# A change to a kernel

A Trainium2 kernel in raw Bass. Each change is traced through the code before it is run; then its result is given, and at the end why.

## The inputs

From the reference program:

~~~python
D_MODEL = 1024
BATCH = 1
SEQ = 256
DEPTH = 2
DEC_BATCH = 8
DEC_SEQ = 1
PAST_LEN = 1024
PAGE_SIZE = 128
PLE_DIM = 256
SSD_EXPAND = 2
SSD_D_INNER = SSD_EXPAND * D_MODEL
SSD_HEADDIM = 64
SSD_HEADS = SSD_D_INNER // SSD_HEADDIM
SSD_GROUPS = 4
SSD_HPG = SSD_HEADS // SSD_GROUPS
SSD_STATE = 128
SSD_CONV = 4
SSD_CHUNK = 128
SSD_CONV_DIM = SSD_D_INNER + 2 * SSD_GROUPS * SSD_STATE
SSD_IN_DIM = SSD_D_INNER + SSD_CONV_DIM + SSD_HEADS
NSA_HEADS = 16
NSA_KV_HEADS = 4
NSA_REP = NSA_HEADS // NSA_KV_HEADS
NSA_HEAD_DIM = D_MODEL // NSA_HEADS
NSA_BLOCK = 64
NSA_TOP_BLOCKS = 16
NSA_WINDOW = 512
NSA_QBLK = 16
NSA_KV_SLOTS = 4
NSA_IN_DIM = NSA_HEADS * NSA_HEAD_DIM + 6 * NSA_KV_HEADS * NSA_HEAD_DIM + 3 * NSA_HEADS
N_EXPERTS = 16
N_EXPERT_GROUPS = 4
EXPERTS_PER_GROUP = N_EXPERTS // N_EXPERT_GROUPS
MOE_TOP_K = 2
D_FF_EXPERT = 512
N_SSD_LAYERS = (DEPTH + 1) // 2
N_NSA_LAYERS = DEPTH // 2
DEEPNORM_ALPHA = (2.0 * DEPTH) ** 0.25
LN_EPS = 1e-5
~~~

The reference program's inputs, by name, type and shape:

~~~text
x_prompt: float32 [1, 256, 1024]
x_sample: float32 [8, 1, 1024]
state_ssm: float32 [1, 8, 32, 64, 128]
state_conv: float32 [1, 8, 3, 3072]
cache_kv: float32 [1, 80, 128, 4, 4, 64]
cache_win: float32 [1, 8, 512, 2, 4, 64]
page_table: int32 [8, 8]
p_prompt: float32 [2, 1, 256, 256]
p_sample: float32 [2, 8, 1, 256]
ssd_w_in: float32 [1, 1024, 5152]
ssd_conv_w: float32 [1, 4, 3072]
ssd_conv_b: float32 [1, 3072]
ssd_dt_bias: float32 [1, 32]
ssd_a_log: float32 [1, 32]
ssd_d: float32 [1, 32]
ssd_norm_g: float32 [1, 2048]
ssd_w_out: float32 [1, 2048, 1024]
nsa_w_in: float32 [1, 1024, 2608]
nsa_pos_w: float32 [1, 2, 64, 4]
nsa_w_out: float32 [1, 1024, 1024]
ln1_g: float32 [2, 1024]
ln1_b: float32 [2, 1024]
ln2_g: float32 [2, 1024]
ln2_b: float32 [2, 1024]
router_w: float32 [1024, 16]
router_bias: float32 [16]
moe_w_gate: float32 [2, 16, 1024, 512]
moe_w_up: float32 [2, 16, 1024, 512]
moe_w_down: float32 [2, 16, 512, 1024]
ple_proj: float32 [2, 256, 1024]
ple_gate: float32 [2, 1024, 1024]
~~~

## The kernel

This version passes the check below. Parts that the changes do not touch are left out, as marked.

~~~python
from contextlib import ExitStack
import numpy as np
import concourse.bass as bass
from concourse import mybir
F32 = mybir.dt.float32
I32 = mybir.dt.int32
ALU = mybir.AluOpType
ACT = mybir.ActivationFunctionType
AX = mybir.AxisListType
P = 128
D = 1024
KD = D // P
SEQ = 256
DB = 8
T = SEQ + DB
QT = SEQ // P
DI, HD, NH, NG, NS, NCONV = 2048, 64, 32, 4, 128, 4
CD = DI + 2 * NG * NS
JX = DI // P
JC = CD // P
AH, AKV, REP, BLK, WIN, PAST, PAGE = 16, 4, 4, 64, 512, 1024, 128
NPG = PAST // PAGE
NBP = PAST // BLK
# ... lines 24 to 26 left out
CH = 4096
# ... lines 28 to 30 left out
class Chain:
    def __init__(self, sem):
        self.sem, self.n = sem, 0
    def __call__(self, eng, ins):
        self.n += 1
        ins.then_inc(self.sem, 1)
        eng.wait_ge(self.sem, self.n)
def trunk(nc, I, O):
    root = ExitStack()
    with root:
        def sem(name):
            return root.enter_context(nc.semaphore(name))
# ... lines 43 to 46 left out
        ident = keep("ident", [P, P])
# ... lines 48 to 55 left out
        wb = keep("pos_softmax", [P, 4, BLK])
        wst = keep("pos_stat", [P, 4])
        kcd = keep("cmp_dec", [P, 4, DB, NBP])
        ptab = keep("page_table", [1, DB * NPG], I32)
        iotaT, tokid = keep("token_numbers", [P, T]), keep("token_ids", [P, 3])
        dve_step, act_step, pool_step = (Chain(sem(n)) for n in ("dve_step", "act_step", "pool_step"))
        ld_const, ld_u = sem("ld_const"), [sem(f"ld_unit{n}") for n in range(8)]
        ld_chunk = [sem("ld_chunk0"), sem("ld_chunk1")]
        chunk_count = [0, 0]
        stored = sem("stored")
        n_stored = [0]
        chunk = [ring[:, 1, c * CH:(c + 1) * CH] for c in range(3)]
        def load_chunk(sp, c, src):
            sp.dma_start(chunk[c][:, 0:src.shape[1]], src).then_inc(ld_chunk[c], 16)
        def store(eng, dst, src):
            n_stored[0] += 16
            eng.dma_start(dst, src).then_inc(stored, 16)
        proj_done, proj_taken = sem("proj_done"), sem("proj_taken")
        x_rows = [nc.dram_tensor(f"x_rows{L}", [T, D], F32, kind="Internal").ap() for L in range(2)]
        def load_unit(sp, L, n, dst):
# ... lines 76 to 82 stand in the diff
            return sp.value_load(ptab[0:1, i:i + 1], min_val=0, max_val=I["cmp_pages"].shape[0] - 1)
        def load_cmp(sp, b):
# ... lines 85 to 90 stand in the diff
        router_sems = [sem("r_" + n) for n in ("log", "sig", "turn", "gate", "rank", "slots", "xtr", "xtok", "idx", "tok", "rows", "got", "over", "row0", "row1")]
        ple_sems = [sem("e_" + n) for n in ("ld", "done", "sig", "out", "proj", "pre")]
        moe_sems = [sem("m_" + n) for n in ("gather", "packed", "gate_up", "silu", "hid", "turned", "ht", "down", "ys", "scatter", "acc")]
        over_sems = [[sem(f"over{L}_{n}") for n in ("ld", "dve", "pe", "act")] for L in range(2)]
# ... lines 95 to 98 left out
        with ExitStack() as ssd:
# ... lines 100 to 108 left out
            with ExitStack() as st:
# ... lines 110 to 118 left out
                NT = JC + 1
                taken = lambda m: 2 * (m + 1)
                nchunk = (NT + 3) // 4
                with nc.Block() as block:
                    @block.sync
                    def _(sp):
                        sp.dma_start(xT[:], I["xT"].rearrange("(k p) t -> p k t", p=P)).then_inc(ld_x, 16)
# ... lines 126 to 145 left out
                    def _(pe):
                        pe.wait_ge(ld_x, 16)
                        for m in range(NT):
# ... lines 149 to 153 left out
                            M = P if m < NT - 1 else NH
                            wc = chunk[s][:, 0:KD * (512 if m < NT - 1 else NH)].rearrange("p (k n) -> p k n", k=KD)
# ... lines 156 to 209 left out
            with ExitStack() as st:
# ... lines 211 to 246 left out
                with nc.Block() as block:
# ... lines 248 to 316 left out
                    def _(pe):
                        tr = nc.tensor.transpose
# ... lines 319 to 501 left out
            with ExitStack() as st:
# ... lines 503 to 505 left out
                o_done, o_taken, d0, t0 = proj_done, proj_taken, JC + 1, 2 * JC + 1
                base = [c * 16 for c in chunk_count]
                with nc.Block() as block:
# ... lines 509 to 524 left out
                    def _(pe):
# ... lines 526 to 531 left out
                        for m in range(KD):
# ... lines 533 to 537 left out
                            wc = chunk[c % 2].rearrange("p (k n) -> p k n", k=JX)
# ... lines 539 to 597 left out
        CAP = 64
        def tail(L, out=None):
            ld_p, e_done, e_sig, e_out, e_proj, e_pre = ple_sems
# ... lines 601 to 605 left out
            with ExitStack() as st:
# ... lines 607 to 655 left out
                with nc.Block() as block:
                    @block.sync
                    def _(sp):
                        sp.dma_start(pT, I["pT"][L].rearrange("(k p) t -> p k t", p=P)).then_inc(ld_p, 16)
                        sp.dma_start(wple, I["ple_proj"][L].rearrange("p (k n) -> p k n", k=2)).then_inc(ld_p, 16)
# ... lines 661 to 672 left out
                        def over_load(e):
                            sp.wait_ge(o_dve, NDV * e + 1)
                            for w, name in enumerate(("moe_w_gate", "moe_w_up", "moe_w_down")):
                                src = I[name][bass.ds(NE * L + e, 1)].rearrange("a p n -> (a p) n")
# ... lines 677 to 680 left out
                        overflow(sp, over_load)
                        if L == 0:
                            load_cmp(sp, 0)
# ... lines 684 to 692 stand in the diff
                                store(sp, out[:, m:m + 2, :], xT[:, m:m + 2, :])
                    @block.tensor
                    def _(pe):
                        tr, mm = nc.tensor.transpose, nc.tensor.matmul
# ... lines 697 to 776 left out
                        def turn(i):
                            pe.wait_ge(hid_ok, n1 + i + 1)
                            if i >= 1:
                                pe.wait_ge(acc_ok, n8 + 8 * (i - 1) + 5)
                            for f in range(NF):
                                last = tr(ob[0][:, f * P:(f + 1) * P], hid[:, f * P:(f + 1) * P], ident[:])
                            last.then_inc(turned, 1)
# ... lines 784 to 839 left out
                        for m in range(KD):
# ... lines 841 to 845 left out
                            wc = unit(n).rearrange("p (k n) -> p k n", k=KD)
# ... lines 847 to 852 left out
                    def _(act):
                        A_ = nc.scalar.activation
# ... lines 855 to 919 left out
                    def _(dve):
# ... lines 921 to 933 left out
                        i1 = V.tensor_tensor(e4, si, sj, ALU.is_equal)
# ... lines 935 to 960 left out
                        for q0, q1, n in ((0, 2, P), (2, 3, DB)):
                            pk = hb[0][0:n, q0 * NE:q1 * NE].rearrange("p (q e) -> p q e", e=NE)
                            i1 = V.tensor_tensor(slot[0:n, q0:q1, :], pk, insel[0:n, q0:q1, :], ALU.mult)
# ... lines 964 to 969 left out
                        def slot_gates(i, n, bank):
                            V.tensor_copy(idxi[:, i:i + n], bank[:, 0:17 * n].rearrange("p (i c) -> p i c", c=17)[:, :, 0]).then_inc(r_tok, 1)
                            V.tensor_copy(idxf[:, i:i + n], bank[:, 0:17 * n].rearrange("p (i c) -> p i c", c=17)[:, :, 0])
                            for h in range(2):
                                r, c = slice(64 * h, 64 * h + 64), 1 + 2 * i + h
                                src = bank[r, c:c + 1] if n == 1 else bank[r, 3:3 + 19 * n].rearrange("p (i c) -> p i c", c=19)[:, :, h]
                                i1 = V.tensor_copy(gcol[r, i:i + n], src)
                            dve_step(dve, i1)
                        onehot(0, 2)
                        for q0, q1, n in ((0, 2, P), (2, 3, DB)):
                            pk = hb[0][0:n, q0 * NE:q1 * NE].rearrange("p (q e) -> p q e", e=NE)
                            i1 = V.tensor_scalar(gover[0:n, q0:q1, :], pk, CAP + 0.5, None, ALU.is_gt)
# ... lines 982 to 992 left out
                        def add(i):
                            for d in range(KD):
# ... lines 995 to 997 left out
                                V.tensor_tensor(acc[:, d, :], acc[:, d, :], sc_bank[d % 4][:, 0:T], ALU.add).then_inc(acc_ok, 1)
                        for i in range(NP2):
# ... lines 1000 to 1006 left out
                            else:
                                dve.wait_ge(r_idx, 2 * L + 2)
                                slot_gates(1, NP2 - 1, ob[1])
                                for j in range(NP2):
                                    i1 = scatter_gates(j)
                                i1.then_inc(r_tok, 1)
# ... lines 1013 to 1015 left out
                        def over_add(e):
                            dve.wait_ge(o_dve, NDV * e + 1)
                            V.tensor_scalar(gox, gto[:], ident[0:NE, bass.ds(e, 1)], None, ALU.mult).then_inc(o_dve, 1)
# ... lines 1019 to 1023 left out
                            for d in range(KD):
                                dve.wait_ge(o_pe, NPE * e + NF + d + 2)
                                V.tensor_tensor(acc[:, d, :], acc[:, d, :], ob[0][:, 0:T], ALU.add).then_inc(o_dve, 1)
                        dve.wait_ge(acc_ok, n8 + 8 * NP2)
                        overflow(dve, over_add, zero_row, lambda: dve.wait_ge(o_dve, 1 + NDV * NE))
                        V.memset(cmax[:], 0.0).then_inc(r_over, 1)
                        ln_b.dve(dve)
                        for m in range(KD):
# ... lines 1032 to 1037 stand in the diff
                return nsa.enter_context(nc.sbuf_tensor(name, shape, dt))
            qT = sb("q_T", [P, KD, T])
            kvT = sb("kv_T", [P, KVT, T])
            oT = sb("o_T", [P, KD, T])
# ... lines 1042 to 1052 left out
            pc = sb("cmp_probs", [P, QT, AH, 4])
            pst = sb("cmp_stat", [P, QT, AH])
            pct = sb("cmp_probs_T", [4 * AH, SEQ])
# ... lines 1056 to 1063 left out
            ss, sw = sb("s_sel", [P, PAST + 1]), sb("s_win", [P, WIN + 1])
            sc, pcn, nb, tmp = sb("s_cmp", [P, NBP]), sb("p_cmp", [P, NBP]), sb("block_bias", [P, NBP]), sb("imp_tmp", [P, NBP])
            nmx, sums, rcp, ex_ = sb("d_negmax", [P, 3]), sb("d_sum", [P, 3]), sb("d_rcp", [P, 3]), sb("excluded", [P, 2])
            pnd = sb("p_new_diag", [P, 2, DB])
            ptd = sb("d_probs_T", [P, 12, P])
            k18 = sb("d_small_keys", [P, 2, DB, 2 + NBP])
            pcd, pnt = sb("d_pcmp_T", [NBP, P]), sb("d_pnew_T", [DB, 2, P])
            ctmp = ss[:, 0:4 * SEQ].rearrange("p (a t) -> p a t", a=4)
            qbd = chunk[2][:, 0:2 * DB * 144].rearrange("p (a c) -> p a c", a=2)
            od = chunk[2][:, 2 * DB * 144:2 * DB * 144 + 512]
# ... lines 1074 to 1088 stand in the diff
                sem("u_" + n) for n in ("score", "soft", "exp", "wgt", "scaled", "tr", "pts", "pv", "ot"))
            k18_ok, gl_ok, s_small, s_half, imp_in, imp_ok, imp_read, win_read, to_exp, exped, p_ok, t_ok, t_taken, o_head, o_turned = (
                sem("d_" + n) for n in ("k18", "gl", "s_small", "s_half", "imp_in", "imp", "imp_read", "win_read", "to_exp", "exped", "p", "t", "tk",
                                        "o_head", "o_turned"))
# ... lines 1093 to 1096 left out
            def load_kv(sp, j):
                s = KV_SLOT[j]
                for g in range(4):
                    if j < 4:
                        b, table, first = 2 * g + j % 2, "ksel_pages", 4 * (j // 2)
                    elif j < 6:
                        sp.dma_start(kv_buf[s][:, g * 1024:(g + 1) * 1024].rearrange("p (c t) -> p c t", c=2), I["kwin"][2 * g + j - 4]).then_inc(ld_kv[s], 16)
                        continue
                    elif (j - 6) % 3 == 2:
                        sp.dma_start(kv_buf[s][:, g * 1024:(g + 1) * 1024].rearrange("p (a c) -> p a c", a=4), I["vwin"][2 * g + (j - 6) // 3]).then_inc(ld_kv[s], 16)
                        continue
                    else:
                        b, table, first = 2 * g + (j - 6) // 3, "vsel_pages", 4 * ((j - 6) % 3)
                    pages = [page_number(sp, b * NPG + first + q) for q in range(4)]
                    for q in range(4):
                        src = I[table][bass.ds(pages[q], 1)].rearrange("a p c -> (a p) c")
                        sp.dma_start(kv_buf[s][:, (4 * g + q) * 256:(4 * g + q + 1) * 256], src).then_inc(ld_kv[s], 16)
# ... lines 1114 to 1119 stand in the diff
                    for b in range(3, DB):
                        sp.wait_ge(c_used, b - 2)
                        load_cmp(sp, b)
                    for j in range(3):
                        sp.wait_ge(c_used, 6 + j)
                        load_kv(sp, j)
                    sp.wait_ge(tile_done, d0 + 20)
                    load_kv(sp, 3)
                    sp.wait_ge(tile_done, d0 + 21)
# ... lines 1129 to 1149 stand in the diff
                        nc.gpsimd.tensor_scalar(s[:, 0:P], s[:, 0:P], wgt[:, u % 6, 0:1], None, ALU.mult).then_inc(scaled, 1)
                        nc.gpsimd.tensor_scalar(s[:, P:3 * P], s[:, P:3 * P], wgt[:, u % 6, 1:2], None, ALU.mult).then_inc(scaled, 1)
                @block.tensor
                def _(pe):
                    tr, mm = nc.tensor.transpose, nc.tensor.matmul
                    for m in range(NT):
                        c, s = m // 4, (m // 4) % 2
                        if m % 4 == 0:
                            pe.wait_ge(ld_chunk[s], n_base[s] + 16 * (c // 2 + 1))
                        if m >= 8:
                            pe.wait_ge(tile_taken, t0 + m - 7)
                        M = P if m < NT - 1 else 3 * AH
                        wc = chunk[s][:, 0:KD * (512 if m < NT - 1 else M)].rearrange("p (k n) -> p k n", k=KD)
# ... lines 1163 to 1165 left out
                    def score(pair):
                        i, kt = pair // 2, (K_WIN if pair % 2 else K_SEL) + pair // 8
                        if pair:
                            pe.wait_ge(soft_done, 4 * pair)
# ... lines 1170 to 1175 left out
                    def turn(u):
                        pe.wait_ge(scaled, 2 * u + 2)
                        if u >= 2:
                            pe.wait_ge(pts_ok, u - 1)
                        elif u == 0:
                            pe.wait_ge(vtok_ok, 2)
                        for a in range(3):
                            last = tr(pt[2 + u % 2][:, a * P:(a + 1) * P], sbuf[:, u % 6, a * P:(a + 1) * P], ident[:])
                        last.then_inc(tr_ok, 1)
                    def values(pair):
                        i, v = pair // 2, pair % 2
                        ob = pt[4 + i % 2]
                        if v == 0:
                            if i == 0:
                                pe.wait_ge(pct_ok, 3)
                            if i >= 2:
                                pe.wait_ge(ot_ok, i - 1)
                            mm(ob[:, 0:SEQ], vci[:, i, :], pct[:], start=True, stop=False, skip_group_check=True)
                        pe.wait_ge(pts_ok, 2 * pair + 2)
# ... lines 1195 to 1199 left out
                            mm(ob[64 * half:64 * half + 64, P:SEQ], vtok[:, 1, vw], pts[:, half, SEQ:3 * P], start=False, stop=v == 1,
                               skip_group_check=True).then_inc(pv_ok, 1)
                    def dec_keys(j):
                        t, a, s = j % 2, j // 2, KV_SLOT[j]
                        if j == 0:
                            pe.wait_ge(q_ok, 1)
                            pe.wait_ge(pct_ok, 2)
                        pe.wait_ge(ld_kv[s], kv_landed(j))
                        k5 = kv_buf[s].rearrange("p (g q c t) -> p g q c t", g=4, q=4, c=2)
                        for p in range(2):
                            for g in range(4):
                                q0 = (2 * g + t) * P + 32 * g
                                last = mm(dp[a][32 * g:32 * g + 32, :], qbd[:, p, q0:q0 + 32], k5[:, g, :, p, :], start=t == 0 and p == 0, stop=t == 1 and p == 1)
                        last.then_inc(kv_used, 1)
                    def dec_small():
                        pe.wait_ge(s_half, 1)
                        pe.wait_ge(k18_ok, 1)
                        for t in range(2):
                            for p in range(2):
                                for g in range(4):
                                    q0 = (2 * g + t) * P + 32 * g
                                    mm(dp[0][32 * g:32 * g + 32, 0:2 + NBP], qbd[:, p, q0:q0 + 32], k18[:, p, 2 * g + t, :], start=t == 0 and p == 0, stop=t == 1 and p == 1)
                        pe.wait_ge(gl_ok, 1)
                        mm(dp[0][:, 18:21], gl[:].rearrange("k b h -> k (b h)"), gsel[:], start=True, stop=True).then_inc(s_small, 1)
                    def dec_importance():
                        pe.wait_ge(imp_in, 1)
                        mm(dp[0][:, 32:32 + NBP], g4[:], pcn[:], start=True, stop=True).then_inc(imp_ok, 1)
                    def dec_window(j):
                        t, s = j - 4, KV_SLOT[j]
                        if j == 4:
                            pe.wait_ge(s_half, 2)
                        pe.wait_ge(ld_kv[s], kv_landed(j))
                        k4 = kv_buf[s].rearrange("p (g c t) -> p g c t", g=4, c=2)
                        for p in range(2):
                            for g in range(4):
                                q0 = (2 * g + t) * P + 32 * g
                                last = mm(dp[1][32 * g:32 * g + 32, :], qbd[:, p, q0:q0 + 32], k4[:, g, p, :], start=t == 0 and p == 0, stop=t == 1 and p == 1)
                        last.then_inc(kv_used, 1)
                    def turn_cmp_values(n):
                        if n == 0:
                            pe.wait_ge(imp_read, 1)
                        elif n == 1:
                            pe.wait_ge(win_read, 1)
                        else:
                            pe.wait_ge(t_taken, n - 1)
                        for b in range(2):
                            for p in range(2):
                                last = tr(dp[n % 2][0:NBP, (2 * b + p) * P:(2 * b + p + 1) * P], kcd[:, 2 + p, 2 * n + b, :], ident[:])
# ... lines 1248 to 1255 stand in the diff
                    def turn_small():
                        pe.wait_ge(t_taken, 6)
                        tr(dp[1][0:NBP, 0:P], sc[:], ident[:])
                        tr(dp[1][0:DB, P:2 * P], pnd[:, 0, :], ident[:])
                        tr(dp[1][0:DB, 2 * P:3 * P], pnd[:, 1, :], ident[:]).then_inc(t_ok, 1)
                    def dec_values(j):
                        t, r, s = (j - 6) // 3, (j - 6) % 3, KV_SLOT[j]
                        o = [dp[0][32 * g:32 * g + 32, t * 256:(t + 1) * 256] for g in range(4)]
                        if j == 6:
                            pe.wait_ge(t_taken, 8)
# ... lines 1266 to 1276 left out
                        last.then_inc(kv_used, 1)
# ... lines 1278 to 1305 left out
                    for i in range(KD):
                        if i == 4:
                            pe.wait_ge(vnew_ok, 1)
                        last = tr((pt[5], dp[1])[i // 4][0:64, (i % 4) * P:(i % 4 + 1) * P], vx[:, i * 64:(i + 1) * 64], ident[:])
                    last.then_inc(pre_tr, 1)
                    for pair in range(NU // 2):
                        if pair + 2 < NU // 2:
                            score(pair + 2)
                        if pair == 0:
                            pe.wait_ge(pc_ok, 1)
                            pe.wait_ge(gtok_ok, 1)
# ... lines 1317 to 1340 stand in the diff
                        if pair >= 1:
                            values(pair - 1)
                        if 12 <= pair <= 14:
                            dec_values(2 * pair - 17)
                        turn(2 * pair + 1)
# ... lines 1346 to 1348 left out
                def _(act):
                    A_ = nc.scalar.activation
                    for m in range(NT):
                        act.wait_ge(tile_done, d0 + m + 1)
                        if m < KD:
                            A_(qT[:, m, :], pb[m % 8][:, 0:T], ACT.Copy, scale=QS).then_inc(tile_taken, 1)
                        elif m < NT - 1:
                            A_(kvT[:, m - KD, :], pb[m % 8][:, 0:T], ACT.Copy).then_inc(tile_taken, 1)
                        else:
                            A_(gT_[:], pb[m % 8][0:3 * AH, 0:T], ACT.Sigmoid).then_inc(tile_taken, 1)
                        c = (m + 1) // 4 + 1
                        if (m + 1) % 4 == 0 and 2 <= c < nchunk:
                            load_chunk(act, c % 2, I["nsa_w_in"][c] if c < nchunk - 1 else I["nsa_w_gates"])
                    def exps(u):
                        act.wait_ge(soft_done, 2 * u + 2)
                        if u >= 6:
                            act.wait_ge(wgt_ok, u - 5)
# ... lines 1366 to 1381 stand in the diff
                        act.wait_ge(pre_tr, q + 1)
                        A_(vtok[:, q, :], pt[2 + q][:], ACT.Copy).then_inc(vtok_ok, 1)
                    act.wait_ge(cexp_in, 1)
                    A_(pc[:], pc[:], ACT.Exp).then_inc(cexp, 1)
                    exps(2)
                    exps(3)
# ... lines 1388 to 1408 stand in the diff
                @block.vector
# ... lines 1410 to 1427 stand in the diff
                    for p in range(2):
                        for half in range(2):
                            r = slice(64 * half, 64 * half + 64)
                            i1 = V.tensor_copy(qbd[r, p, :].rearrange("q (b c) -> q b c", c=144)[:, :, 8 * p + 4 * half:8 * p + 4 * half + 4],
                                               qT[r, 4 * p:4 * p + 4, SEQ:T].rearrange("q r b -> q b r"))
                    i1.then_inc(q_ok, 1)
                    dve.wait_ge(tile_taken, t0 + KD + 4)
                    for a in range(4):
                        i1 = V.tensor_tensor(ctmp[:, a, :].rearrange("p (n l) -> p n l", l=BLK), kvT[:, a, 0:SEQ].rearrange("p (n l) -> p n l", l=BLK),
                                             wb[:, a:a + 1, :].to_broadcast([P, 4, BLK]), ALU.mult)
                    dve_step(dve, i1)
                    V.tensor_reduce(kc[:].rearrange("p a n -> p (a n)"), ctmp[:].rearrange("p a (n l) -> p (a n) l", l=BLK), AX.X, ALU.add).then_inc(kc_ok, 1)
                    dve.wait_ge(kc_ok, 1)
                    for p in range(2):
                        for half in range(2):
                            r, base = slice(64 * half, 64 * half + 64), 288 * p + 16 * half
                            V.tensor_copy(kcx[r, p, half, :], kc[r, p, :])
                            i1 = V.tensor_copy(vx[r, base:base + 272].rearrange("q (r c) -> q r c", c=68)[:, :, 0:4],
                                               kc[r, 2 + p:3 + p, :].to_broadcast([64, 4, 4]))
                    i1.then_inc(kc_ok, 1)
                    compress(DB - 1)
                    dve.wait_ge(ld_nc, 16 * 11)
                    def soft(u):
# ... lines 1451 to 1456 left out
                        V.tensor_reduce(nm[:, u % 6, 0:1], s[:, 0:P], AX.X, ALU.max, negate=True).then_inc(soft_done, 1)
                        V.tensor_reduce(nm[:, u % 6, 1:2], s[:, P:3 * P], AX.X, ALU.max, negate=True).then_inc(soft_done, 1)
# ... lines 1459 to 1468 left out
                    def take_half(a):
                        dve.wait_ge(kv_used, 2 * a + 2)
                        V.tensor_tensor(ss[:, a * 512:(a + 1) * 512], dp[a][:], biasd[:, a * 512:(a + 1) * 512], ALU.add).then_inc(s_half, 1)
                    def cmp_scores():
# ... lines 1473 to 1477 left out
                        V.tensor_reduce(nmx[:, 0:1], sc[:], AX.X, ALU.max, negate=True).then_inc(to_exp, 1)
                    def cmp_probs():
                        dve.wait_ge(exped, 1)
                        dve_step(dve, V.reciprocal(rcp[:, 0:1], sums[:, 0:1]))
                        V.tensor_scalar(pcn[:], sc[:], rcp[:, 0:1], None, ALU.mult).then_inc(imp_in, 1)
                        dve.wait_ge(imp_in, 1)
                        V.tensor_scalar(sc[:], pcn[:], gd[:, 0:1], None, ALU.mult).then_inc(p_ok, 1)
                    def exclude():
                        dve.wait_ge(imp_ok, 1)
                        V.tensor_copy(tmp[:], dp[0][:, 32:32 + NBP]).then_inc(imp_read, 1)
                        dve.wait_ge(imp_read, 1)
                        dve_step(dve, V.tensor_reduce(ex_[:, 0:1], tmp[:, 1:NBP], AX.X, ALU.min))
                        dve_step(dve, V.tensor_scalar(nb[:], tmp[:], ex_[:, 0:1], None, ALU.is_equal))
                        dve_step(dve, V.tensor_tensor(nb[:], nb[:], idx[:], ALU.mult))
                        dve_step(dve, V.tensor_reduce(ex_[:, 1:2], nb[:, 1:NBP], AX.X, ALU.max))
                        dve_step(dve, V.tensor_scalar(nb[:], idx[:], ex_[:, 1:2], NEG, ALU.is_equal, ALU.mult))
                        s3 = ss[:, 0:PAST].rearrange("p (n l) -> p n l", l=BLK)
                        dve_step(dve, V.tensor_tensor(s3, s3, nb[:].unsqueeze(2).to_broadcast([P, NBP, BLK]), ALU.add))
                        V.tensor_reduce(nmx[:, 1:2], ss[:], AX.X, ALU.max, negate=True).then_inc(to_exp, 1)
                    def window_scores():
                        dve.wait_ge(kv_used, 6)
# ... lines 1499 to 1507 stand in the diff
                        V.tensor_scalar(pnd[:, v - 1, :], mb[:], x[:, x.shape[1] - 1:x.shape[1]], None, ALU.mult).then_inc(p_ok, 1)
                    soft(0)
                    soft(1)
                    dve.wait_ge(pre_tr, 3)
                    V.tensor_copy(gtok[:], dp[0][:, 0:96].rearrange("p (q c) -> p q c", q=QT)).then_inc(gtok_ok, 1)
                    dve.wait_ge(pre_tr, 4)
                    V.tensor_copy(vnew[:], dp[1][0:DB, :]).then_inc(vnew_ok, 1)
# ... lines 1515 to 1522 left out
                    V.tensor_tensor(f(pc), f(pc), bc, ALU.subtract).then_inc(cexp_in, 1)
# ... lines 1524 to 1530 left out
                    dve.wait_ge(gtok_ok, 1)
                    dve_step(dve, V.tensor_tensor(pst[:], pst[:], g3[:, :, :, 0], ALU.mult))
                    V.tensor_tensor(f(pc), f(pc), bc, ALU.mult).then_inc(pc_ok, 1)
# ... lines 1534 to 1536 left out
                    V.tensor_copy(vci[:, 0:4, :], pt[5][0:64, :].rearrange("p (i m) -> p i m", i=4)).then_inc(pct_ok, 1)
                    V.tensor_copy(vci[:, 4:8, :], dp[1][0:64, :].rearrange("p (i m) -> p i m", i=4)).then_inc(pct_ok, 1)
                    for u in range(NU):
                        if u + 4 < NU:
                            soft(u + 4)
                        if u == 0:
                            dve.wait_ge(pc_tr, 1)
                            V.tensor_copy(pct[:], dp[0][0:64, 0:SEQ]).then_inc(pct_ok, 1)
                        if u + 2 < NU:
                            scale(u + 2)
                        if u == 1:
                            for p in range(2):
                                V.tensor_copy(k18[:, p, :, 0:1], kvT[:, K_SEL + p, SEQ:T].unsqueeze(2))
                                V.tensor_copy(k18[:, p, :, 1:2], kvT[:, K_WIN + p, SEQ:T].unsqueeze(2))
                                i1 = V.tensor_copy(k18[:, p, :, 2:2 + NBP], kcd[:, p, :, :])
# ... lines 1552 to 1569 stand in the diff
                            V.tensor_copy(pnt[:], dp[1][0:DB, P:3 * P].rearrange("p (a c) -> p a c", a=2)).then_inc(t_taken, 1)
                        if u >= 7 and (u - 7) % 4 == 0:
                            out_tile((u - 7) // 4)
                    out_tile(KD - 1)
                    dve.wait_ge(o_turned, 1)
                    for p in range(2):
                        for half in range(2):
                            for t in range(2):
                                r, h0 = slice(64 * half, 64 * half + 64), 8 * p + 4 * half
                                V.tensor_copy(oT[r, 4 * p:4 * p + 4, SEQ:T].rearrange("q r (g t) -> q t g r", t=2)[:, t],
                                              dp[1][r, (2 * t + p) * P:(2 * t + p + 1) * P].rearrange("q (g x h) -> q x g h", x=2, h=AH)[:, t, :, h0:h0 + 4])
            chunk_count[0] += (nchunk + 1) // 2
# ... lines 1582 to 1597 stand in the diff
                @block.vector
                def _(dve):
                    for m in range(KD):
                        dve.wait_ge(o_done, d0 + m + 1)
# ... lines 1602 to 1610 stand in the diff
            def _(sp):
                sp.wait_ge(stored, n_stored[0])
def consts():
    c = {}
    r = np.arange(P)
    c["ident"] = np.eye(P, dtype=np.float32)
# ... lines 1617 to 1644 left out
def kernel(x_prompt, x_sample, state_ssm, state_conv, cache_kv, cache_win, page_table, p_prompt, p_sample,
# ... lines 1646 to 1694 left out
    I = {n: nc.dram_tensor("in_" + n, a.shape, mybir.dt.from_np(a.dtype), kind="ExternalInput").ap() for n, a in ins.items()}
# ... lines 1696 to 1709 left out
~~~

## The check

Each version is built for the chip and then run in the instruction-level simulator with its race detector on. The run must end, and the outputs must be finite and agree with the reference within bounds. A version can fail by a data race, a semaphore race, a deadlock, NaN or inf, wrong values, a read of memory that it has not written, or a refusal by the build. The simulator fills memory that was never written with NaN and refuses most reads of bytes that still belong to an earlier tile. The race detector takes semaphore waits and drains, with what follows from them, as order. Queue order serves between TensorE's matmuls and transposes, except in the row-tile case below; on another engine it does not order a compute instruction's write after an earlier compute instruction's read, whatever the distance. It also counts as data races, when nothing orders them, two engines on one PSUM bank and 32-partition quadrant, reads included; two matmuls from different row tiles of one tiling mode into one bank and quadrant; and two Pool instructions in which different Q7 cores both read or both write the same 16 partitions, the cores being counted from each operand's start partition. A wait on an engine's compute instruction covers its earlier compute instructions. Most reads of SBUF or PSUM bytes last written under another tensor's name are refused, padding included.

## Change 1, to the kernel above

~~~diff
--- before.py
+++ after.py
@@ -76,7 +76,7 @@
             i, r = n // 6, n % 6
             src = I[("moe_w_gate", "moe_w_up", "moe_w_down")[r // 2]][NE * L + 2 * i + r % 2] if i < NE // 2 else I["ple_gate"][2 * L + r]
             sp.dma_start(dst, src).then_inc(ld_u[n % 8], 16)
-        ld_cmp = [sem(f"ld_cmp{n}") for n in range(3)]
+        ld_cmp, c_used = [sem(f"ld_cmp{n}") for n in range(3)], sem("c_used")
         cmp_slot = lambda b: (b + 2) % 3
         cmp_buffer = lambda b: ring[:, 0, cmp_slot(b) * CH:(cmp_slot(b) + 1) * CH].rearrange("p (n c t) -> p n c t", n=NPG, c=4)
         def page_number(sp, i):
@@ -85,6 +85,12 @@
             pages = [page_number(sp, b * NPG + n) for n in range(NPG)]
             for n in range(NPG):
                 sp.dma_start(cmp_buffer(b)[:, n], I["cmp_pages"][bass.ds(pages[n], 1)].rearrange("a p c t -> (a p) c t")).then_inc(ld_cmp[cmp_slot(b)], 16)
+        def cmp_multiply(eng, b, a):
+            x = cmp_buffer(b)[:, :, a, :].rearrange("p n (c l) -> p n c l", l=BLK)
+            return eng.tensor_tensor(x, x, wb[:, a:a + 1, :].unsqueeze(1).to_broadcast([P, NPG, 2, BLK]), ALU.mult)
+        def cmp_sum(eng, b, a):
+            x = cmp_buffer(b)[:, :, a, :].rearrange("p n (c l) -> p n c l", l=BLK)
+            return eng.tensor_reduce(kcd[:, a, b, :].rearrange("p (n c) -> p n c", c=2), x, AX.X, ALU.add)
         def unit_value(L, n):
             return 16 * (L * (7 if n % 8 < 2 else 6) + n // 8 + 1)
         ln_sems = [sem("ln_" + n) for n in ("mean", "cent", "sq", "var", "sqrt", "norm", "out")]
@@ -684,9 +690,8 @@
                             sp.wait_ge(ln_sems[0], 2 * L + 2)
                             for c in range(2):
                                 load_chunk(sp, c, I["nsa_w_in"][c])
-                            for c in range(2):
-                                sp.wait_ge(e_done, 4 * c + 4)
-                                load_cmp(sp, 1 + c)
+                            sp.wait_ge(e_done, 4)
+                            load_cmp(sp, 1)
                         if out is not None:
                             for m in range(0, KD, 2):
                                 sp.wait_ge(e_out, KD * L + m + 2)
@@ -1032,6 +1037,16 @@
                             dve.wait_ge(e_sig, KD * L + m + 1)
                             dve_step(dve, V.tensor_tensor(sgm[:, m % 2, :], sgm[:, m % 2, :], ple[:, m, :], ALU.mult))
                             V.tensor_tensor(xT[:, m, :], sgm[:, m % 2, :], acc[:, m, :], ALU.add).then_inc(e_out, 1)
+                            if L == 0 and m < 4:
+                                if m == 0:
+                                    dve.wait_ge(ld_cmp[cmp_slot(0)], 16 * NPG)
+                                i1 = cmp_multiply(V, 0, m)
+                                if m == 3:
+                                    dve_step(dve, i1)
+                            elif L == 0:
+                                i1 = cmp_sum(V, 0, m - 4)
+                                if m == 7:
+                                    i1.then_inc(c_used, 1)
         tail(0)
         with ExitStack() as nsa:
             def sb(name, shape, dt=F32):
@@ -1074,15 +1089,16 @@
             pb = [nsa.enter_context(nc.psum_tensor(f"na{i}", [P, 512], F32)) for i in range(8)]
             pt, dp = pb[0:6], pb[6:8]
             kv_buf = [ring[:, 0, n * CH:(n + 1) * CH] for n in range(3)] + chunk[0:2]
-            KV_SLOT = (1, 2, 0, 3, 4, 1, 2, 0, 3, 1, 2, 0)
+            KV_SLOT = (1, 2, 0, 3, 4, 1, 2, 0, 3, 4, 1, 2)
             kv_dmas = lambda j: 4 if j in (4, 5, 8, 11) else 16
             kv_landed = lambda j: sum(16 * kv_dmas(m) for m in range(j + 1) if KV_SLOT[m] == KV_SLOT[j])
             tile_done, tile_taken, d0, t0 = proj_done, proj_taken, JC + 1 + KD, 2 * JC + 1 + KD
             NT = KD + KVT + 1
             nchunk = (NT + 3) // 4
             n_base = [16 * c for c in chunk_count]
-            c_used = sem("c_used")
+            c_mult = sem("c_mult")
             ld_kv, kv_used, q_zero, q_ok, ld_nc = [sem(f"d_ldkv{n}") for n in range(5)], sem("d_kv_used"), sem("d_q_zero"), sem("d_q_ok"), sem("n_ld")
+            ld_wo = sem("n_ld_wo")
             kc_ok, pre_tr, vtok_ok, gtok_ok, vnew_ok, csc, cexp_in, cexp, pc_ok, pc_tr, pct_ok = (
                 sem("h_" + n) for n in ("kc", "pre_tr", "vtok", "gtok", "vnew", "csc", "cexp_in", "cexp", "pc", "pc_tr", "pct"))
             score_done, soft_done, ex_done, wgt_ok, scaled, tr_ok, pts_ok, pv_ok, ot_ok = (
@@ -1114,6 +1130,7 @@
             with nc.Block() as block:
                 @block.sync
                 def _(sp):
+                    load_cmp(sp, 2)
                     for dst, n in ((dm, "dist_masked"), (cbias, "cmp_bias"), (cmask, "cmp_mask"), (biasd, "bias_dec"), (biasw, "bias_win"), (cbd, "bias_cmp"),
                                    (g4, "same_group"), (idx, "block_idx"), (mb, "batch_mask"), (gmask, "gate_mask"), (gsel, "gate_sel")):
                         sp.dma_start(dst[:], I[n]).then_inc(ld_nc, 16)
@@ -1129,21 +1146,23 @@
                     load_kv(sp, 4)
                     sp.wait_ge(tile_taken, t0 + NT)
                     store(sp, O["kv"], kvT[:])
-                    for j in range(5, 9):
+                    for j in range(5, 12):
                         sp.wait_ge(kv_used, j - 4)
                         load_kv(sp, j)
-                    for j in range(9, 12):
-                        sp.wait_ge(kv_used, j - 3)
-                        load_kv(sp, j)
-                    load_chunk(sp, 1, I["nsa_w_out"][1])
+                    sp.wait_ge(kv_used, 8)
+                    sp.dma_start(kv_buf[0], I["nsa_w_out"][0]).then_inc(ld_wo, 16)
                     sp.wait_ge(kv_used, 9)
-                    load_chunk(sp, 0, I["nsa_w_out"][0])
-                    for n in (1, 2, 0):
-                        sp.wait_ge(kv_used, 12 if n == 0 else 9 + n)
+                    sp.dma_start(kv_buf[3], I["nsa_w_out"][1]).then_inc(ld_wo, 16)
+                    for n in (1, 2):
+                        sp.wait_ge(kv_used, 10 + n)
                         load_unit(sp, 1, n, kv_buf[n])
                 @block.gpsimd
                 def _(pool):
                     nc.gpsimd.memset(qbd, 0.0).then_inc(q_zero, 1)
+                    for b in range(1, DB):
+                        pool.wait_ge(ld_cmp[cmp_slot(b)], 16 * NPG * (b // 3 + 1))
+                        for a in range(2, 4):
+                            cmp_multiply(nc.gpsimd, b, a).then_inc(c_mult, 1)
                     for u in range(NU):
                         pool.wait_ge(wgt_ok, u + 1)
                         s = sbuf[:, u % 6, :]
@@ -1248,8 +1267,8 @@
                         last.then_inc(t_ok, 1)
                     def turn_probs(n):
                         pe.wait_ge(t_taken, n + 3)
-                        pe.wait_ge(p_ok, 2 if n < 2 else 3)
-                        x = ss[:, n * 512:(n + 1) * 512] if n < 2 else sw[:, 0:WIN]
+                        pe.wait_ge(p_ok, 2 if n == 0 else 3)
+                        x = ss[:, (n - 1) * 512:n * 512] if n else sw[:, 0:WIN]
                         for a in range(4):
                             last = tr(dp[n % 2][:, a * P:(a + 1) * P], x[:, a * P:(a + 1) * P], ident[:])
                         last.then_inc(t_ok, 1)
@@ -1317,24 +1336,26 @@
                             for q in range(QT):
                                 last = tr(dp[0][0:64, q * P:(q + 1) * P], pc[:, q].rearrange("p h n -> p (h n)"), ident[:])
                             last.then_inc(pc_tr, 1)
-                        if 1 <= pair <= 4:
-                            dec_keys(pair - 1)
-                        if 5 <= pair <= 6:
-                            dec_window(pair - 1)
-                        if pair == 7:
+                        if pair <= 3:
+                            dec_keys(pair)
+                        if pair == 5:
+                            dec_window(4)
+                        if pair == 6:
                             dec_importance()
-                        if 9 <= pair <= 10:
-                            turn_cmp_values(2 * pair - 18)
+                        if 8 <= pair <= 9:
+                            turn_cmp_values(2 * pair - 16)
+                        if 10 <= pair <= 11:
+                            turn_probs(2 * pair - 20)
+                        turn(2 * pair)
+                        if pair == 3:
+                            dec_small()
+                        if pair == 5:
+                            dec_window(5)
+                        if 8 <= pair <= 9:
+                            turn_cmp_values(2 * pair - 15)
+                        if pair == 10:
+                            turn_probs(1)
                         if pair == 11:
-                            turn_probs(0)
-                            turn_probs(1)
-                        turn(2 * pair)
-                        if pair == 4:
-                            dec_small()
-                        if 9 <= pair <= 10:
-                            turn_cmp_values(2 * pair - 17)
-                        if pair == 11:
-                            turn_probs(2)
                             turn_small()
                         if 12 <= pair <= 14:
                             dec_values(2 * pair - 18)
@@ -1366,16 +1387,15 @@
                         s = sbuf[:, u % 6, :]
                         A_(s[:, 0:P], s[:, 0:P], ACT.Exp, bias=nm[:, u % 6, 0:1], accum_out=sm[:, u % 6, 0:1]).then_inc(ex_done, 1)
                         A_(s[:, P:3 * P], s[:, P:3 * P], ACT.Exp, bias=nm[:, u % 6, 1:2], accum_out=sm[:, u % 6, 1:2]).then_inc(ex_done, 1)
-                    def dec_exp(n):
-                        act.wait_ge(to_exp, n + 1)
-                        x = (sc, ss, sw)[n]
+                    def dec_exp(x, n, ready):
+                        act.wait_ge(to_exp, ready)
                         A_(x[:], x[:], ACT.Exp, bias=nmx[:, n:n + 1], accum_out=sums[:, n:n + 1]).then_inc(exped, 1)
                     def take_cmp_values(n):
                         act.wait_ge(t_ok, n + 1)
                         A_(vcd[:, 2 * n:2 * n + 2, :].rearrange("p b d -> p (b d)"), dp[n % 2][0:NBP, :], ACT.Copy).then_inc(t_taken, 1)
                     def take_probs(n):
                         act.wait_ge(t_ok, n + 5)
-                        A_(ptd[:, 4 * n:4 * n + 4, :].rearrange("p a c -> p (a c)"), dp[n % 2][:], ACT.Copy).then_inc(t_taken, 1)
+                        A_(ptd[:, 4 * (n + 2) % 12:4 * (n + 2) % 12 + 4, :].rearrange("p a c -> p (a c)"), dp[n % 2][:], ACT.Copy).then_inc(t_taken, 1)
                     exps(0)
                     exps(1)
                     for q in range(QT):
@@ -1388,21 +1408,20 @@
                     for u in range(NU):
                         if u + 4 < NU:
                             exps(u + 4)
-                        if u == 11:
-                            dec_exp(0)
-                        if u in (17, 18):
-                            dec_exp(u - 16)
-                        if u == 22:
-                            take_probs(0)
-                            take_probs(1)
+                        if u == 9:
+                            dec_exp(sc, 0, 1)
+                        if u == 13:
+                            dec_exp(sw, 2, 2)
+                        if u == 15:
+                            dec_exp(ss, 1, 3)
                         act.wait_ge(tr_ok, u + 1)
                         if u >= 2:
                             act.wait_ge(pv_ok, u - 1)
                         A_(pts[:, u % 2, :], pt[2 + u % 2][:, 0:3 * P], ACT.Copy).then_inc(pts_ok, 1)
-                        if 18 <= u <= 21:
-                            take_cmp_values(u - 18)
-                        if u == 22:
-                            take_probs(2)
+                        if 16 <= u <= 19:
+                            take_cmp_values(u - 16)
+                        if 20 <= u <= 22:
+                            take_probs(u - 20)
                         if u == 30:
                             act.wait_ge(kv_used, 12)
                             A_(od, dp[0][:], ACT.Copy).then_inc(o_head, 1)
@@ -1410,18 +1429,18 @@
                 def _(dve):
                     V = nc.vector
                     def compress(b):
-                        x4 = [cmp_buffer(b)[:, :, a, :].rearrange("p n (c l) -> p n c l", l=BLK) for a in range(4)]
                         dve.wait_ge(ld_cmp[cmp_slot(b)], 16 * NPG * (b // 3 + 1))
-                        for a in range(4):
-                            i1 = V.tensor_tensor(x4[a], x4[a], wb[:, a:a + 1, :].unsqueeze(1).to_broadcast([P, NPG, 2, BLK]), ALU.mult)
-                        dve_step(dve, i1)
-                        for a in range(4):
-                            i1 = V.tensor_reduce(kcd[:, a, b, :].rearrange("p (n c) -> p n c", c=2), x4[a], AX.X, ALU.add)
-                        i1.then_inc(c_used, 1)
+                        cmp_multiply(V, b, 0)
+                        dve_step(dve, cmp_multiply(V, b, 1))
+                        cmp_sum(V, b, 0)
+                        cmp_sum(V, b, 1)
+                        dve.wait_ge(c_mult, 2 * b)
+                        cmp_sum(V, b, 2)
+                        cmp_sum(V, b, 3).then_inc(c_used, 1)
                     V.memset(kcx[:], 0.0)
                     i1 = V.memset(vx[:], 0.0)
                     dve_step(dve, i1)
-                    for b in range(DB - 1):
+                    for b in range(1, DB - 1):
                         compress(b)
                     dve.wait_ge(q_zero, 1)
                     dve.wait_ge(tile_taken, t0 + KD)
@@ -1499,9 +1518,8 @@
                         V.tensor_tensor(sw[:, 0:WIN], dp[1][:], biasw[:], ALU.add).then_inc(win_read, 1)
                         dve.wait_ge(win_read, 1)
                         V.tensor_reduce(nmx[:, 2:3], sw[:], AX.X, ALU.max, negate=True).then_inc(to_exp, 1)
-                    def dec_probs(v):
-                        x = (None, ss, sw)[v]
-                        dve.wait_ge(exped, 1 + v)
+                    def dec_probs(x, v, ready):
+                        dve.wait_ge(exped, ready)
                         dve_step(dve, V.reciprocal(rcp[:, v:v + 1], sums[:, v:v + 1]))
                         dve_step(dve, V.tensor_tensor(rcp[:, v:v + 1], rcp[:, v:v + 1], gd[:, v:v + 1], ALU.mult))
                         dve_step(dve, V.tensor_scalar(x[:], x[:], rcp[:, v:v + 1], None, ALU.mult))
@@ -1552,18 +1570,20 @@
                             i1.then_inc(k18_ok, 1)
                         if u == 2:
                             V.tensor_tensor(gl[:], gT_[:, SEQ:T].unsqueeze(2).to_broadcast([48, DB, AH]), gmask[:].unsqueeze(1).to_broadcast([48, DB, AH]), ALU.mult).then_inc(gl_ok, 1)
-                        if u in (6, 10):
-                            take_half((u - 6) // 4)
-                        if u == 10:
+                        if u in (4, 8):
+                            take_half(u // 4 - 1)
+                        if u == 8:
                             cmp_scores()
-                        if u == 13:
+                        if u == 11:
                             cmp_probs()
-                        if u == 15:
+                        if u == 12:
                             window_scores()
+                        if u == 14:
+                            exclude()
                         if u == 16:
-                            exclude()
-                        if u in (20, 21):
-                            dec_probs(u - 19)
+                            dec_probs(sw, 2, 2)
+                        if u == 18:
+                            dec_probs(ss, 1, 3)
                         if u == 24:
                             dve.wait_ge(t_ok, 8)
                             V.tensor_copy(pcd[:], dp[1][0:NBP, 0:P])
@@ -1582,16 +1602,15 @@
             chunk_count[1] += nchunk // 2
             o_done, o_taken = proj_done, proj_taken
             d0, t0 = (n + JC + 2 * KD + KVT + 2 for n in (0, JC))
-            base = [16 * c for c in chunk_count]
             with nc.Block() as block:
                 @block.tensor
                 def _(pe):
                     for m in range(KD):
                         if m % 4 == 0:
-                            pe.wait_ge(ld_chunk[m // 4], base[m // 4] + 16)
+                            pe.wait_ge(ld_wo, 16 * (m // 4 + 1))
                         if m >= 4:
                             pe.wait_ge(o_taken, t0 + m - 3)
-                        wc = chunk[m // 4].rearrange("p (k n) -> p k n", k=KD)
+                        wc = kv_buf[3 * (m // 4)].rearrange("p (k n) -> p k n", k=KD)
                         for k in range(KD):
                             last = nc.tensor.matmul(pb[m % 4][:, 0:T], wc[:, k, (m % 4) * P:(m % 4 + 1) * P], oT[:, k, :], start=k == 0, stop=k == KD - 1)
                         last.then_inc(o_done, 1)
@@ -1602,9 +1621,9 @@
                         nc.vector.scalar_tensor_tensor(xT[:, m, :], xT[:, m, :], ALPHA, pb[m % 4][:, 0:T], ALU.mult, ALU.add).then_inc(o_taken, 1)
                 @block.sync
                 def _(sp):
+                    sp.wait_ge(o_done, d0 + 4)
+                    load_unit(sp, 1, 0, kv_buf[0])
                     sp.wait_ge(stored, n_stored[0])
-            for c in range(2):
-                chunk_count[c] += 1
         tail(1, out=O["y"])
         with nc.Block() as block:
             @block.sync
~~~

### Trace

**Step 1. The hunks.**
- Root: `c_used` moves up; `cmp_multiply` and `cmp_sum` are new, over ring slots, `wb` and `kcd`.
- Tail SP: only page set 1 is loaded after `e_done` 4.
- Tail DVE: set 0 is compressed in the L == 0 output loop.
- NSA setup: `KV_SLOT` gives j = 9, 10, 11 the slots 4, 1, 2; new `c_mult` and `ld_wo`.
- NSA SP: set 2 is loaded at block start, the KV waits change, and w_out goes to `kv_buf[0]` and `kv_buf[3]` under `ld_wo`.
- Pool: multiplies a = 2, 3 for b = 1..7.
- PE: `turn_probs` reordered; `dec_keys` moves from pairs 1..4 to 0..3; the window, importance and turn work moves.
- ACT and DVE: exps, takes, halves and probabilities move.
- Output block: weights come from `kv_buf[0]` and `kv_buf[3]`; unit 0 is loaded after `o_done` d0+4.

**Step 2. Compression of set 0 in the tail.** `dve.wait_ge(ld_cmp[cmp_slot(0)], 16 * NPG)` waits 128 on slot 2, which `load_cmp(sp, 0)` fills. m = 0..3 multiply a = 0..3, and `dve_step` at m = 3 covers the earlier three. m = 4..7 sum, and m = 7 raises `c_used` to 1. SP issues the load before its wait on `ln_sems[0]`, so no cycle appears here. The code that writes `wb` is left out, so its timing cannot be read off.

**Step 3. Sets 1..7 shared between DVE and Pool.** Slots for b = 1..7 are 0, 1, 2, 0, 1, 2, 0. The load waits are 128·(b//3+1): b = 1 → 128, b = 4 → 256, b = 7 → 384, matching the count per slot. DVE takes a = 0, 1 and Pool a = 2, 3, which are disjoint columns. `dve.wait_ge(c_mult, 2 * b)` is 2 at b = 1, 8 at b = 4, 14 at b = 7, and Pool adds two per b. Reloading at b = 3 waits for `c_used` 1 (set 0, slot 2), and b = 7 waits for 5 (set 4, slot 0). Pool operands are all in SBUF and start at partition 0, so each core keeps its own partitions. This part is ordered.

**Step 4. KV slots.** For j = 5..11 the wait is `kv_used` j−4. j = 5 reuses slot 1 of j = 0 (1); j = 8 slot 3 of j = 3 (4); j = 9 slot 4 of j = 4 (5); j = 10 slot 1 of j = 5 (6); j = 11 slot 2 of j = 6 (7). w_out[0] overwrites slot 0 after j = 7 (8), and w_out[1] slot 3 after j = 8 (9). Units 1 and 2 wait 11 and 12, after j = 10 and j = 11. Every reuse has its reader counted.

**Step 5. `dec_keys` at pair 0.** At pair 0 PE now runs, in order:
- `score(2)`, waiting for `soft_done` 8;
- the waits on `pc_ok` and `gtok_ok`;
- two transposes `tr(dp[0][0:64, q * P:(q + 1) * P], pc...)`, incrementing `pc_tr`;
- `dec_keys(0)`, since `if pair <= 3: dec_keys(pair)`.

`dec_keys(0)` has a = 0, so it writes `dp[a][32 * g:32 * g + 32, :]`: all 128 partitions and 512 columns of `dp[0]`, with `start` true at p = 0. The transposed compressed probabilities sit in `dp[0][0:64, 0:256]` and must be read first. Who waits for that read?

The reader is DVE at u = 0: `dve.wait_ge(pc_tr, 1)`, then `V.tensor_copy(pct[:], dp[0][0:64, 0:SEQ]).then_inc(pct_ok, 1)`. Which value of `pct_ok` does it give? The two `vci` copies before the loop each add one, giving 1 and 2, and this copy gives 3. `values` agrees by waiting for `pct_ok` 3 before it uses `pct`. But `dec_keys(0)` waits only:

`pe.wait_ge(q_ok, 1)`, `pe.wait_ge(pct_ok, 2)`, `pe.wait_ge(ld_kv[s], kv_landed(j))`.

The value 2 is met by the `vci` copies, before the `pct` copy.

**Step 6. Could another wait at pair 0 supply the order?** `q_ok` comes from the `qbd` copies, far earlier on DVE. `ld_kv[1]` at 256 follows loads gated by `c_used` 6, also earlier. `soft_done` 8 stands for units 0..3; unit 4 is scored by `DVE` in `soft(u + 4)` at u = 0, before the copy, and would give 10. `pc_ok` precedes `pc_tr`. None comes after the copy.

In the earlier placement, `dec_keys(0)` ran at pair 1 behind `score(3)`, whose `pe.wait_ge(soft_done, 4 * pair)` is 12. That needs `soft(5)`, issued at DVE u = 1 after the `pct` copy, and a wait on an engine's compute instruction covers its earlier compute instructions. The old order came from there, and the move takes it away. `turn(0)` also comes only after the new call.

So the DVE read of bank 6, partitions 0..63, and the PE write of the same bank and quadrants are unordered. The Trainium skill's PSUM page says two engines on one bank and quadrant at the same time raise a collision, reads included. The bytes overlap too, so the probabilities can be overwritten before they are copied.

**Step 7. Later moves on `dp`.** `take_half(0)` at u = 4 waits `kv_used` 2; `dec_small` after `turn(6)` waits `s_half` 1. `take_half(1)` at u = 8 waits `kv_used` 4; `dec_window(4)` waits `s_half` 2. `cmp_values` n = 0 and 1 wait `imp_read` and `win_read`. `turn_probs(0)` reads `sw` after `p_ok` 2 and n = 1, 2 read `ss` after `p_ok` 3, matching one increment each from `cmp_probs`, `dec_probs(sw)` and `dec_probs(ss)`. `take_probs` writes blocks 8, 0, 4 of `ptd`, keeping sw in the last third. `to_exp` counts 1, 2, 3 match sc, sw, ss. No further fault shows here.

**Step 8. `ld_wo`.** Both weight DMAs add 16 to one semaphore. The second is issued on `kv_used` 9, which does not wait for the first to land. PE then does `pe.wait_ge(ld_wo, 16 * (m // 4 + 1))`, 16 at m = 0. Can the second DMA's increments help meet 16? The Trainium skill's DMA page says engines finish independently, and that two in-flight DMAs on one semaphore let such a wait pass early. No printed line separates them, so this is a semaphore race as well, but in the block after the attention.

**Step 9. Output block.** m = 0..3 read `kv_buf[0]`, and unit 0 overwrites it after `o_done` d0+4, which is all four tiles. The `chunk_count` and `base` removals go together, and the printed tail loads chunks only at L == 0.

**Step 10. Weighing.** Two faults stand. The one met first is at pair 0 of the NSA block: `dec_keys(0)` writes `dp[0]` with only `pct_ok` 2 in hand while the DVE copy that makes it 3 may still be pending. It holds on every schedule as a missing order. The shared `ld_wo` comes later and would be a semaphore race. The forecast is a data race on PSUM `dp[0]`.

Verdict before the run: it fails with a data race (chance of passing: 4 in 100).

### Result

The version failed with a data race.

~~~text
PsumBankConflict: PSUM bank conflict (core 0): DVE READ(na6) and the earlier PE WRITE(na6) both use PSUM bank 6, partitions 0-31, and nothing orders them: the earlier instruction is PE instruction #1651 and engine DVE is only synchronized with PE instructions through #1646.
Prior Instruction I-8164 :  PE Matmult out=[dt.float32@na6_set:[[512, 32], [1, 512]]] in=[dt.float32@expert_ring_set+4224:[[24576, 128], [256, 4], [1, 128]], dt.float32@expert_ring_set+21632:[[24576, 128], [1, 32]]] start_tensor_calc=False stop_tensor_calc=False tile_size=(128, 32) tile_position=(0, 0) 
Current Instruction I-9172 : DVE TensorCopy wait:S[h_pc_tr]>=1 out=[dt.float32@cmp_probs_T_set:[[256, 64], [1, 256]]] in=[dt.float32@na6_set:[[512, 64], [1, 256]]]  update:S[h_pct]++1
~~~

## Trying a fix

Step 5 found it: I-8164 is `dec_keys(0)` writing `na6`, `dp[0]`; I-9172 is the `pct` copy behind `h_pc_tr`. Its increment makes `pct_ok` 3, so `dec_keys(0)` must wait for 3. Step 8's race needs one `ld_wo` semaphore per weight half.

~~~diff
--- before.py
+++ after.py
@@ -1099,5 +1099,5 @@
             c_mult = sem("c_mult")
             ld_kv, kv_used, q_zero, q_ok, ld_nc = [sem(f"d_ldkv{n}") for n in range(5)], sem("d_kv_used"), sem("d_q_zero"), sem("d_q_ok"), sem("n_ld")
-            ld_wo = sem("n_ld_wo")
+            ld_wo = [sem(f"n_ld_wo{c}") for c in range(2)]
             kc_ok, pre_tr, vtok_ok, gtok_ok, vnew_ok, csc, cexp_in, cexp, pc_ok, pc_tr, pct_ok = (
                 sem("h_" + n) for n in ("kc", "pre_tr", "vtok", "gtok", "vnew", "csc", "cexp_in", "cexp", "pc", "pc_tr", "pct"))
@@ -1151,7 +1151,7 @@
                         load_kv(sp, j)
                     sp.wait_ge(kv_used, 8)
-                    sp.dma_start(kv_buf[0], I["nsa_w_out"][0]).then_inc(ld_wo, 16)
+                    sp.dma_start(kv_buf[0], I["nsa_w_out"][0]).then_inc(ld_wo[0], 16)
                     sp.wait_ge(kv_used, 9)
-                    sp.dma_start(kv_buf[3], I["nsa_w_out"][1]).then_inc(ld_wo, 16)
+                    sp.dma_start(kv_buf[3], I["nsa_w_out"][1]).then_inc(ld_wo[1], 16)
                     for n in (1, 2):
                         sp.wait_ge(kv_used, 10 + n)
@@ -1223,5 +1223,5 @@
                         if j == 0:
                             pe.wait_ge(q_ok, 1)
-                            pe.wait_ge(pct_ok, 2)
+                            pe.wait_ge(pct_ok, 3)
                         pe.wait_ge(ld_kv[s], kv_landed(j))
                         k5 = kv_buf[s].rearrange("p (g q c t) -> p g q c t", g=4, q=4, c=2)
@@ -1608,5 +1608,5 @@
                     for m in range(KD):
                         if m % 4 == 0:
-                            pe.wait_ge(ld_wo, 16 * (m // 4 + 1))
+                            pe.wait_ge(ld_wo[m // 4], 16)
                         if m >= 4:
                             pe.wait_ge(o_taken, t0 + m - 3)
~~~

The value 3 puts the copy out of `dp[0]` before the key matmuls. No cycle is visible: `score(2)` and the `pc_tr` transposes precede `dec_keys(0)` on PE, and DVE needs only these to reach the copy. Each `ld_wo` semaphore now takes a single DMA, so 16 means that half has landed. One more semaphore is taken. The remaining risk is a hidden fault in the moved decode work or in left-out lines, such as the timing of `wb`. Chance of passing: 85 in 100.

The patched version passed the check.

The pass confirms that `pct_ok` 3 orders the copy before `dec_keys(0)`, in the simulator (not run on a chip). The patch cures both faults. The `ld_wo` hunks were not tested alone. Step 8's race "needs" no second semaphore: a wait for 32 would serve. "DVE needs only these" is false: it also waits for `pre_tr` 4, raised before the pair loop.

## Why change 1 failed

The deciding rule is in the message and on the Trainium skill's PSUM page: two engines on one bank and quadrant need an order, reads included. Before the change, the wait in `score(3)` protected these lines. A chip is exposed too: a PSUM_COLLISION with wrong reads, or probabilities overwritten before the copy.

The trace in hindsight. The forecast was right, by the real cause. Steps 5 and 6 decided it, and both hold on the order. One wording in step 6 is wrong: unit 4 is scored by PE in `score(2)`, and DVE's `soft(4)` takes its maxima.

Step 8's second fault is real: the second DMA's increments are ordered neither after PE's wait for 16 nor after the first DMA's. No run reported it. The patched version gives each half its own semaphore, so its pass does not show what the shared one would have done. Step 2 left the writer of `wb` open, on left-out lines; the pass shows no complaint there in the simulator.

To carry over. When a PE call that rewrites a PSUM bank is moved earlier, recount each semaphore it waits on against the other engines' last accesses to that bank and quadrant, reads included, and check whether a wait in a call that used to precede it, such as `score(3)`, was supplying the order.
